# A change to a kernel

A Trainium2 kernel in raw Bass. Each change is traced through the code before it is run; then its result is given, and at the end why.

## The inputs

From the reference program:

~~~python
D_MODEL = 1024
BATCH = 1
SEQ = 1024
DEPTH = 1
BRANCH_WIDTH = D_MODEL // 2
N_BRANCHES = 3
GM_CHUNK = 128
GM_GROUPS = 8
GM_GROUP_DIM = BRANCH_WIDTH // GM_GROUPS
DN_HEADS = 4
DN_HEAD_DIM = BRANCH_WIDTH // DN_HEADS
DN_CHUNK = 64
CONV_WIDTH = 4
SB_HEADS = 8
SB_HEAD_DIM = BRANCH_WIDTH // SB_HEADS
SB_BLOCK = 128
D_FF = 4 * D_MODEL
NORM_EPS = 1e-6
PROJ_SIZES = (BRANCH_WIDTH, BRANCH_WIDTH, BRANCH_WIDTH, BRANCH_WIDTH, BRANCH_WIDTH, BRANCH_WIDTH, DN_HEADS, DN_HEADS, BRANCH_WIDTH, BRANCH_WIDTH, BRANCH_WIDTH, N_BRANCHES * D_MODEL)
P_IN = 9 * BRANCH_WIDTH + 2 * DN_HEADS + N_BRANCHES * D_MODEL
kernel_name = "hybrid_gated_gmlp_deltanet_stickbreaking"
_drawn_inputs = setup_inputs
def setup_inputs(seed: int = 0) -> dict:
    key = jax.random.key(seed)
    ks = jax.random.split(key, 16)
    f32 = jnp.float32
    nrm = lambda k, shp: jax.random.normal(k, shp, f32)
    x = nrm(ks[0], (BATCH, SEQ, D_MODEL))
    norm_g = 1.0 + 0.05 * nrm(ks[1], (DEPTH, 4, D_MODEL))
    w_in = nrm(ks[2], (DEPTH, D_MODEL, P_IN)) * D_MODEL ** -0.5
    b_in = 0.01 * nrm(ks[3], (DEPTH, P_IN))
    sgu_ln_g = 1.0 + 0.05 * nrm(ks[4], (DEPTH, BRANCH_WIDTH))
    sgu_ln_b = 0.01 * nrm(ks[5], (DEPTH, BRANCH_WIDTH))
    w_spatial = nrm(ks[6], (DEPTH, GM_GROUPS, GM_CHUNK, GM_CHUNK)) * GM_CHUNK ** -0.5
    b_spatial = 1.0 + 0.05 * nrm(ks[7], (DEPTH, GM_GROUPS, GM_CHUNK))
    conv_w = nrm(ks[8], (DEPTH, CONV_WIDTH, 3 * BRANCH_WIDTH)) * CONV_WIDTH ** -0.5
    a_log = jnp.log(jax.random.uniform(ks[9], (DEPTH, DN_HEADS), f32, 1.0, 16.0))
    dt = jnp.exp(jax.random.uniform(ks[10], (DEPTH, DN_HEADS), f32, float(np.log(1e-3)), float(np.log(1e-1))))
    dt_bias = dt + jnp.log(-jnp.expm1(-dt))
    dn_norm_g = 1.0 + 0.05 * nrm(ks[11], (DEPTH, DN_HEAD_DIM))
    w_branch = nrm(ks[12], (DEPTH, N_BRANCHES, BRANCH_WIDTH, D_MODEL)) * BRANCH_WIDTH ** -0.5
    w_out = nrm(ks[13], (DEPTH, D_MODEL, D_MODEL)) * D_MODEL ** -0.5
    w_ff1 = nrm(ks[14], (DEPTH, D_MODEL, D_FF)) * D_MODEL ** -0.5
    w_ff2 = nrm(ks[15], (DEPTH, D_FF, D_MODEL)) * D_FF ** -0.5
    return {"x": x, "norm_g": norm_g, "w_in": w_in, "b_in": b_in,
            "sgu_ln_g": sgu_ln_g, "sgu_ln_b": sgu_ln_b, "w_spatial": w_spatial, "b_spatial": b_spatial,
            "conv_w": conv_w, "a_log": a_log, "dt_bias": dt_bias, "dn_norm_g": dn_norm_g,
            "w_branch": w_branch, "w_out": w_out, "w_ff1": w_ff1, "w_ff2": w_ff2}
def setup_inputs(seed=0):
    import zlib
    import numpy as np
    out = dict(_drawn_inputs(seed))
    spreads = {}
    factors = {'b_in': 4.605, 'sgu_ln_g': 4.056, 'sgu_ln_b': 8.0, 'b_spatial': 2.834, 'dn_norm_g': 2.815}
    for name, (base, spread) in spreads.items():
        noise = np.random.default_rng([zlib.crc32(name.encode()), seed]).standard_normal(out[name].shape)
        drawn = base * np.exp(spread * noise) if base else spread * noise
        out[name] = jnp.asarray(drawn.astype(out[name].dtype))
    for name, factor in factors.items():
        out[name] = (out[name] * factor).astype(out[name].dtype)
    return out
~~~

## The kernel

This version passes the check below. Parts that the changes do not touch are left out, as marked.

~~~python
import concourse.bass as bass
from concourse import mybir
from contextlib import ExitStack
import numpy as np
P = 128
D = 1024
S = 1024
KT = D // P
HALF = 512
BW = 512
EPS = 1e-6
NCH = S // P
# ... lines 13 to 31 left out
C_ID, C_UPI, C_UPS, C_LOI, C_LEV = 0, 1, 2, 3, 4
N_LEV = 7
N_CONST = C_LEV + N_LEV
V_NORM = 0
V_BIN = V_NORM + 32
V_LNG = V_BIN + 60
V_LNB = V_LNG + 4
V_CONV = V_LNB + 4
V_DNG = V_CONV + 48
# ... lines 41 to 43 left out
V_BSP = V_BBD + 8
N_COLS = V_BSP + 4 * P
def hybrid_decoder_layer(nc, xT, w_stream, w_bd, w_spT, cols_in, consts_in, outT):
# ... lines 47 to 51 left out
    rowsT = nc.dram_tensor("decay_beta_rows", (2, 4, S), f32, kind="Internal").ap()
# ... lines 53 to 58 left out
    def sb(name, shape, dt=f32):
        return scope[0].enter_context(nc.sbuf_tensor(name, shape, dt))
    def sem(name):
        return top.enter_context(nc.semaphore(name))
    with top:
        consts = sb("consts", [P, N_CONST, P])
        cols = sb("cols", [P, N_COLS])
        ident = consts[:, C_ID, :]
        ones = sb("ones", [P, P])
        eps_tile = sb("eps", [P, 1])
# ... lines 69 to 75 stand in the diff
        act_hi = sb("act_hi", [P, KT, S], f32r)
        act_lo = sb("act_lo", [P, KT, S], f32r)
        bd_g = sb("bd_g", [P, 4, NCH])
        bd_beta = sb("bd_beta", [P, 4, NCH])
        bd_gc = sb("bd_gc", [P, 4, NCH])
        bd_egc = sb("bd_egc", [P, 4, NCH])
        same_block = [None] + [consts[:, C_LEV + lev - 1, :] for lev in range(1, N_LEV)]
# ... lines 83 to 92 left out
        with scope[0]:
# ... lines 94 to 103 left out
            bt = [sb(f"bt{s}", [P, 4, NCH]) for s in range(5)]
            bd_rows = sb("bd_rows", [4 * NCH, 2, P])
        scope[0] = ExitStack()
        with scope[0]:
            d_x = [sb(f"d_x{s}", [P, S]) for s in range(2)]
            d_z = sb("d_z", [P, S])
            d_q = sb("d_q", [P, S])
            d_gB = sb("d_gB", [P, NCH, P])
            d_bB = sb("d_bB", [P, NCH, P])
            d_eg = sb("d_eg", [P, NCH, P])
            d_dt = sb("d_dt", [P, NCH, P])
            d_at = sb("d_at", [P, NCH, P])
            d_qk = sb("d_qk", [P, NCH, P])
            d_kb = sb("d_kb", [P, NCH, P])
            d_kt = sb("d_kt", [P, NCH, P])
            d_vb = sb("d_vb", [P, NCH, P])
            d_TT = sb("d_TT", [P, NCH, P])
            d_out = sb("d_out", [P, NCH, P])
            d_wt = sb("d_wt", [P, NCH, P])
            d_r = [sb(f"d_r{s}", [P, S]) for s in range(2)]
            d_tail = sb("d_tail", [P, NCH])
            d_last = sb("d_last", [P, NCH])
            d_S = sb("d_S", [P, P])
# ... lines 127 to 137 stand in the diff
            a_vT = sb("a_vT", [P, S])
# ... lines 139 to 211 left out
        z_bank = [bank("z0"), bank("z1")]
        c_bank = bank("cumsum")
        o_bank = bank("attn_out")
        d_bank = [bank("dn0"), bank("dn1")]
        y_bank = [o_bank, c_bank]
        x_bank = [z_bank[0], o_bank]
        ones_set, cols_loaded = sem("ones_set"), sem("cols_loaded")
# ... lines 219 to 234 left out
        gw_load, gu_load = sem("gw_load"), sem("gu_load")
# ... lines 236 to 242 stand in the diff
        dn_eg, dn_min = sem("dn_eg"), sem("dn_min")
# ... lines 244 to 250 stand in the diff
        z_ready, b_ready, keep_ready, p_ready, a_raw, a_ready = (
# ... lines 252 to 254 left out
        y_stored = [sem(f"y_stored{T}") for T in range(2)]
# ... lines 256 to 278 left out
        t_scl, t_sum, t_hi, t_lo = dn_scan_mm, dn_scan_ev, g_turned, g_bias
        TSCL0, TSUM0, THI0, TLO0 = 64, 60, 8, 8
# ... lines 281 to 287 stand in the diff
        ev_a, ev_d = bank_read
# ... lines 289 to 299 left out
        def load_weights(sp, n, s, back=0):
# ... lines 301 to 356 left out
        def take_projection(act, n, s, hf, func, shift=0):
# ... lines 358 to 361 left out
            nc.scalar.activation(stage[s][:, HALF * hf:HALF * hf + HALF], g_bank[hf][:], func,
                                 bias=cols[:, ds(V_BIN + 2 * (n + shift) + s, 1)]).then_inc(bank_read[hf], 1)
        def store_projection(sp, n, s, early=False, shift=0):
# ... lines 365 to 372 left out
        def sp_block(sp, n, s, early=False):
# ... lines 374 to 462 left out
        def oldest(x):
# ... lines 464 to 475 stand in the diff
        def halves(lev, g):
            t = whole(d_T[lev % 2], slice(4 * g, 4 * g + 4))
            return t[:, 0:256], t[:, 256:512]
        def next_order(lev, g, high):
            t = whole(d_T[(lev + 1) % 2], slice(4 * g, 4 * g + 4))
            if lev == N_LEV - 1:
                return t.rearrange("p (n two i) -> p n two i", two=2, i=64)[:, :, high, :]
            return t.rearrange("p (b h two i) -> p h b two i", b=2, two=2, i=2 ** lev)[:, :, :, high, :]
        def as_next(t, lev):
            if lev == N_LEV - 1:
                return t.rearrange("p (n i) -> p n i", i=64)
            return t.rearrange("p (h b i) -> p h b i", b=2, i=2 ** lev)
        def high_weights(lev, g):
            return d_B[:, 512 * (lev % 2) + 256 * g:512 * (lev % 2) + 256 * g + 256]
# ... lines 490 to 502 stand in the diff
            near = [block_of(v % NBK)[3] / HALF for v in range(X, X + LEAD + 1) if v < 4 * NBK]
# ... lines 504 to 650 left out
        def _(sp):
# ... lines 652 to 718 left out
            for s in range(2):
# ... lines 720 to 727 stand in the diff
                sp.dma_start(g_v[:, 2 * r:2 * r + 2, :], pT[ROW_V[r]:ROW_V[r] + 2].rearrange("k p s -> p k s")).then_inc(g_load[r], 16)
            def store_head(h):
                sp.wait_ge(dn_out, 2 * h + 2)
                sp.dma_start(yT[4 + h], d_o).then_inc(dn_yst, 16)
            sp.wait_ge(rows_stored, 16)
            load_rows(0)
            sp.wait_ge(dn_conv, 12)
# ... lines 735 to 963 left out
        def _(act):
# ... lines 965 to 972 left out
            for hf in range(2):
                t = slice(HALF * hf, HALF * hf + HALF)
                for k in range(KT):
# ... lines 976 to 982 left out
                    if k == 0:
                        nc.scalar.activation(sum0[:, t], x_sb[:, k, t], ACT.Square).then_inc(x_sq, 1)
                    else:
# ... lines 986 to 988 left out
                        nc.scalar.activation(sq0[c % 2][:], x_sb[:, k, t], ACT.Square).then_inc(x_sq, 1)
                    if (hf, k) == (0, 0):
# ... lines 991 to 997 stand in the diff
            nc.scalar.activation(wbd_parts[:], ident[:, None, :].broadcast_to([P, KT, P]), ACT.Copy, scale=0.0).then_inc(wbd_zero, 1)
            act.wait_ge(wbd_zero, 1)
            nc.scalar.activation(wbd_parts[:, :, 0:8], wbd[:], ACT.Copy).then_inc(small, 1)
            def normal_upper(k):
                act.wait_ge(ht_ready, k + 1)
                nc.scalar.activation(act_hi[:, k, :], h_t[k % 2][:], ACT.Copy).then_inc(ht_hi, 1)
# ... lines 1004 to 1071 left out
            def beside():
# ... lines 1073 to 1096 stand in the diff
            for j in range(3):
                silu(0, j)
# ... lines 1099 to 1109 stand in the diff
                for x, name in enumerate(DN_STAGES):
                    for g in range(2):
                        c = slice(4 * g, 4 * g + 4)
                        p3 = d_bank[g][:].rearrange("p (n c) -> p n c", c=P)
                        if name[0] == "x":
# ... lines 1115 to 1128 stand in the diff
                    if n == 0:
                        act.wait_ge(dn_z, 16 * i + 16)
                        nc.scalar.activation(d_z[:], d_z[:], ACT.Silu).then_inc(dn_zsilu, 1)
# ... lines 1132 to 1143 stand in the diff
                    if n == 3:
# ... lines 1145 to 1157 stand in the diff
            for b in range(4):
# ... lines 1159 to 1161 left out
                nc.scalar.activation(g_sq[b % 2][:], g_v[:, b, :], ACT.Square).then_inc(g_squared, 1)
# ... lines 1163 to 1398 left out
        def _(pe):
# ... lines 1400 to 1491 left out
            def turn(Y):
# ... lines 1493 to 1528 left out
            def beside():
                pe_beside(pe, b)
            def chunk(t, n):
                return t[:, P * n:P * n + P]
# ... lines 1533 to 1552 stand in the diff
                            pe.wait_ge(dn_x[g], N_LEV * i + 1)
# ... lines 1554 to 1557 left out
                        for j in range(2 if name[0] in "xy" else 0):
                            q, o = 2 * g + j, d_bank[g][:, P * j:P * j + P]
                            if name[0] == "x":
                                lev, of = int(name[1:]), slice(P * j, P * j + P)
                                low, high = halves(lev, g)
                                nc.tensor.transpose(o, high[:, of], ident)
                                last = nc.tensor.matmul(x_bank[g][:, of], high_weights(lev, g)[:, of], low[:, of],
                                                        start=True, stop=True)
                            else:
                                last = nc.tensor.matmul(o, d_TT[:, q, :], d_X[:, q, :], start=True, stop=True)
                        for m in range(0 if name[0] in "xy" else 4):
# ... lines 1569 to 1618 stand in the diff
            def channel_sums(of):
                for hf in range(2):
                    nc.tensor.matmul(d_bank[hf][:], ones[:], of[:, HALF * hf:HALF * hf + HALF], start=True, stop=True).then_inc(g_total, 1)
# ... lines 1622 to 1754 left out
        def _(dve):
# ... lines 1756 to 1814 left out
            for hf in range(2):
                dve.wait_ge(bd_mm, hf + 1)
# ... lines 1817 to 1823 stand in the diff
                nc.vector.tensor_tensor(t, t, turned_at.rearrange("p (n c) -> p n c", c=P), ALU.add).then_inc(lev_made, 1)
            for lev in range(1, N_LEV):
                dve.wait_ge(lev_made, LMADE0 + 2 + lev)
                nc.vector.tensor_tensor(same_block[lev], same_block[lev], same_block[lev - 1] if lev > 1 else ident, ALU.add).then_inc(lev_made, 1)
            dve.wait_ge(bd_mm, 3)
            nc.vector.tensor_tensor(bd[:], c_bank[:, 0:64].rearrange("p (n c) -> p n c", c=8),
# ... lines 1830 to 1834 left out
            nc.vector.scalar_tensor_tensor(bt[1][:], bt[0][:], -1.0, bt[0][:], ALU.mult, ALU.min).then_inc(small, 1)
            dve.wait_ge(small, 9)
            nc.vector.scalar_tensor_tensor(bt[0][:], bt[0][:], 0.0, bt[2][:], ALU.max, ALU.add).then_inc(small, 1)
            dve.wait_ge(small, 10)
            nc.vector.scalar_tensor_tensor(bd_g[:], bt[0][:], -1.0, bt[3][:], ALU.mult, ALU.mult).then_inc(small, 1)
            split_lo(dve, N_SB, 0)
# ... lines 1841 to 1847 stand in the diff
            end_phase(dve, 1)
            nc.vector.memset(a_floor[:, 0:S - P], 0.0).then_inc(masks_set, 1)
            nc.vector.tensor_copy(a_floor[:, S - P:S], up_incl).then_inc(masks_set, 1)
            nc.vector.tensor_tensor(a_past[:], lo_incl, ident, ALU.subtract).then_inc(masks_set, 1)
# ... lines 1852 to 1854 left out
            for j in range(3):
                nc.vector.memset(d_in[j][:, 0:3], 0.0).then_inc(dn_dve, 1)
            dve.wait_ge(masks_set, 7)
# ... lines 1858 to 1870 stand in the diff
                X, u = divmod(Y, 2)
# ... lines 1872 to 1899 left out
            for X in range(-LEAD, 4 * NBK + 2):
# ... lines 1901 to 1913 left out
                    dve_beside(dve, b, lag=4)
# ... lines 1915 to 1926 stand in the diff
            def per_row(t, h, c):
                return t[:, h, c][:, :, None].broadcast_to([P, c.stop - c.start, P])
            def mask(m, n=4):
                return m[:, None, :].broadcast_to([P, n, P])
            local = [3]
            def chained(ins):
                local[0] += 1
# ... lines 1934 to 1987 stand in the diff
                            nc.vector.tensor_tensor(d_at[:, c, :], p3, d_at[:, c, :], ALU.mult).then_inc(dn_taken[g], 1)
# ... lines 1989 to 2000 stand in the diff
                                part = below.rearrange("p (m h b i) -> p b m h i", m=4, b=2, i=2)[:, r]
                                one = ident.rearrange("p (h b i) -> p b h i", b=2, i=2)[:, r, None].broadcast_to([P, 4, 32, 2])
                                last = nc.vector.tensor_tensor(out, part, one, ALU.add)
                            last.then_inc(dn_x[g], 1)
                        if name[0] == "x":
                            nc.vector.tensor_tensor(d_X[:, 2 * g:2 * g + 2, :], x_bank[g][:, 0:256].rearrange("p (n c) -> p n c", c=P), mask(same_block[int(name[1:])], 2), ALU.mult).then_inc(dn_x[g], 1)
                        if name[0] == "y":
                            lev = int(name[1:])
                            nc.vector.tensor_tensor(next_order(lev, g, 0), as_next(halves(lev, g)[0], lev), as_next(d_bank[g][:, 0:256], lev),
                                                    ALU.subtract).then_inc(dn_taken[g], 1)
                            if g and lev == 1 and i:
                                scale_head(i - 1)
                            if g and lev == 2 and i:
                                gate_head(i - 1)
# ... lines 2015 to 2026 stand in the diff
                            nc.vector.tensor_copy(d_S[:], z_bank[0][:, P:2 * P]).then_inc(dn_scan_ev, 1)
                        else:
                            dve.wait_ge(dn_scan_ev, 15 * i + 2 * n)
                            nc.vector.scalar_tensor_tensor(d_S[:], d_S[:], d_last[:, n:n + 1], z_bank[0][:, P:2 * P],
                                                           ALU.mult, ALU.add).then_inc(dn_scan_ev, 1)
                    if nxt:
                        if n == 0:
# ... lines 2034 to 2050 stand in the diff
            end_phase(dve, 3)
            b8 = Beside(PAIR_SG, SG_SLOTS, (ACT.Identity,) * 4)
            dve.wait_ge(g_load[0], 32)
            nc.vector.tensor_tensor(g_sum[:], g_v[:, 0, :], g_v[:, 1, :], ALU.add).then_inc(g_added, 1)
# ... lines 2055 to 2090 left out
            for b in range(4):
# ... lines 2092 to 2099 left out
                for hf in range(2):
                    t = slice(HALF * hf, HALF * hf + HALF)
                    dve.wait_ge(g_mixed, 2 * b + hf + 1)
                    bias = cols[:, None, V_BSP + P * b:V_BSP + P * b + P].broadcast_to([P, 4, P])
# ... lines 2104 to 2434 left out
        @block.gpsimd
# ... lines 2436 to 2444 stand in the diff
                        if lev == 1:
                            pool.wait_ge(dn_taken[g], 1 + dn_use(i, DN_STAGES.index("gram")))
                        elif lev > 2:
# ... lines 2448 to 2459 stand in the diff
def kernel(x, norm_g, w_in, b_in, sgu_ln_g, sgu_ln_b, w_spatial, b_spatial, conv_w, a_log, dt_bias, dn_norm_g,
# ... lines 2461 to 2490 left out
    cols = np.concatenate([
# ... lines 2492 to 2514 left out
~~~

## The check

Each version is built for the chip and then run in the instruction-level simulator with its race detector on. The run must end, and the outputs must be finite and agree with the reference within bounds. A version can fail by a data race, a semaphore race, a deadlock, NaN or inf, wrong values, a read of memory that it has not written, or a refusal by the build. The simulator fills memory that was never written with NaN and refuses most reads of bytes that still belong to an earlier tile. The race detector takes semaphore waits and drains, with what follows from them, as order. Queue order serves between TensorE's matmuls and transposes, except in the row-tile case below; on another engine it does not order a compute instruction's write after an earlier compute instruction's read, whatever the distance. It also counts as data races, when nothing orders them, two engines on one PSUM bank and 32-partition quadrant, reads included; two matmuls from different row tiles of one tiling mode into one bank and quadrant; and two Pool instructions in which different Q7 cores both read or both write the same 16 partitions, the cores being counted from each operand's start partition. A wait on an engine's compute instruction covers its earlier compute instructions. Most reads of SBUF or PSUM bytes last written under another tensor's name are refused, padding included.

## Change 1, to the kernel above

~~~diff
--- before.py
+++ after.py
@@ -69,7 +69,7 @@
         eps = eps_tile[:]
         up_incl, up_strict, lo_incl = consts[:, C_UPI, :], consts[:, C_UPS, :], consts[:, C_LOI, :]
         bd_sub = sb("bd_sub", [P, 4, NCH])
-        sb("to_next_line", [P, 16])
+        eps_ss = sb("eps_ss", [P, 16])[:, 0:1]
         w_raw = [sb(f"w_raw{s}", [P, KT * P]) for s in range(2)]
         w_hi = [sb(f"w_hi{s}", [P, KT, P], f32r) for s in range(2)]
         w_lo = [sb(f"w_lo{s}", [P, KT, P], f32r) for s in range(2)]
@@ -127,11 +127,17 @@
             d_vn = sb("d_vn", [P, P])
             d_T = [rstd0[:].rearrange("p (n c) -> p n c", c=P), sb("d_T1", [P, NCH, P])[:]]
             d_X = sb("d_X", [P, 4, P])
-            sb("kept_attention", [P, 408])
+            one_left = sb("one_left", [P, P])
+            d_R = sb("d_R", [P, P])
+            d_ss, d_len, d_s, d_sub = (sb(n, [P, NCH]) for n in ("d_ss", "d_len", "d_s", "d_sub"))
+            sb("kept_attention", [P, 408 - 2 * P - 4 * NCH])
             d_in = [sb(f"d_in{s}", [P, 3 + S]) for s in range(3)]
             d_x.append(sb("d_x2", [P, S]))
         d_B = d_bB[:].rearrange("p n c -> p (n c)")
         d_o = d_out[:].rearrange("p n c -> p (n c)")
+        d_k = [d_x[1][:], d_kb[:].rearrange("p n c -> p (n c)")]
+        d_f = d_wt[:].rearrange("p n c -> p (n c)")
+        d_q2, d_kT = d_r[0], d_r[1][:].rearrange("p (n c) -> p n c", c=P)
         scope[0] = ExitStack()
         with scope[0]:
             a_q, a_k = [sb("a_q0", [P, S])], [sb("a_k0", [P, S])]
@@ -236,7 +242,7 @@
         small = sem("small")
         bd_mm, wbd_zero, bdT_ready = sem("bd_mm"), sem("wbd_zero"), sem("bdT_ready")
         dn_loaded, dn_conv, dn_silu, dn_sq = sem("dn_loaded"), sem("dn_conv"), sem("dn_silu"), sem("dn_sq")
-        dn_zsilu, dn_osq, dn_ks, dn_qs = (sem(n) for n in ("dn_zsilu", "dn_osq", "dn_ks", "dn_qs"))
+        dn_zsilu, dn_osq, dn_kS, dn_R = (sem(n) for n in ("dn_zsilu", "dn_osq", "dn_kS", "dn_R"))
         dn_prod = [sem(f"dn_prod{g}") for g in range(2)]
         dn_taken = [sem(f"dn_taken{g}") for g in range(2)]
         dn_dve, dn_out = sem("dn_dve"), sem("dn_out")
@@ -244,7 +250,7 @@
         dn_x, dn_b = ([sem(f"{n}{g}") for g in range(2)] for n in ("dn_x", "dn_b"))
         lev_turned, lev_made, LMADE0, dn_sub = ones_set, cols_loaded, 16, x_root
         dn_scan_mm, dn_scan_ev = sem("dn_scan_mm"), sem("dn_scan_ev")
-        dn_root, dn_oroot, dn_yst = sem("dn_root"), sem("dn_oroot"), sem("dn_yst")
+        dn_norm, dn_oroot, dn_yst = sem("dn_norm"), sem("dn_oroot"), sem("dn_yst")
         dn_z, dn_q = sem("dn_z"), sem("dn_q")
         rows_stored, dn_rows = sem("rows_stored"), sem("dn_rows")
         vT_loaded, at_loaded, at_vt, at_v = sem("vT_loaded"), sem("at_loaded"), sem("at_vt"), sem("at_v")
@@ -281,7 +287,7 @@
         f_st, FST0 = [at_loaded, vT_loaded], (128, 64)
         ev_st, EST0, su_st, SST0 = dn_b, 24, g_load, 32
         h_sum, HSUM0 = g_scaled, 4
-        r_ld, RLD0 = [dn_loaded, dn_z, dn_rows, gu_load], (192, 64, 128, 32)
+        r_ld, RLD0 = [dn_loaded, dn_z, dn_rows, gu_load], (192, 64, 64, 32)
         w_ld, WLD0 = [raw_loaded[0], yc_ld[0], raw_loaded[1], yc_ld[1]], (16 * 64, 16, 16 * 64, 16)
         old_ld, old_st, OLD0, old_sum, OLDSUM0 = yc_ld[2], yc_ld[3], 16, masks_set, 7
         c_up, c_low, CUP0 = hi_ready[0], lo_ready[0], 64
@@ -464,12 +470,12 @@
             return BLOCKS[x][1] == 0
         LAST_OF = [max(x for x in range(NBK) if BLOCKS[x][0] == p) for p in range(len(ORDER))]
         RAWS = [2 * sum(newest(v) for v in range(x)) for x in range(NBK + 1)]
-        DN_STAGES = ["gram", "qk", "kT", "vT"]
+        DN_STAGES = ["gram", "qk", "vT"]
         for lev in range(1, N_LEV):
             DN_STAGES += [f"x{lev}", f"y{lev}"]
-        DN_STAGES += ["turn", "w"]
+        DN_STAGES += ["turn"]
         NDS = len(DN_STAGES)
-        DN_USES = NDS + 3
+        DN_USES = NDS + 2
         TAPS_AT = [[], [0], [1], [2, 3], [4, 5], [6, 7], [8, 9]]
         def split_columns(t, lev, high):
             return t.rearrange("p (b two i) -> p b two i", two=2, i=2 ** lev)[:, :, high, :]
@@ -490,13 +496,21 @@
         def whole(t, c):
             return t[:, c, :].rearrange("p n c -> p (n c)")
         DN_FUNCS = (ACT.Identity, ACT.Gelu, ACT.Identity) * 4
-        DN_PRO = [11, 2, 6]
-        DN_HEAD = [2, 3, 1, 2, 1, 2, 1, 5] + [0, 3.2] * (NDS - 5) + [0, 1.5] + [1.5] * (2 * NCH) + [5]
+        DN_PRO = [11, 8]
+        DN_HEAD = [2, 3, 1, 3, 2, 5] + [0, 3.3] * (NDS - 4) + [0, 3] + [1.05] * (3 * NCH) + [5]
         DN_SLOTS = DN_PRO + DN_HEAD * 4
         def dn_use(i, x):
-            return 2 + DN_USES * i + x + 1
+            return 1 + DN_USES * i + x + 1
         def o_use(i):
-            return dn_use(i, NDS + 2 if i < 3 else NDS)
+            return dn_use(i, NDS + 1 if i < 3 else NDS)
+        def kT_use(h):
+            return dn_use(h - 1, NDS) if h else 1
+        def summed(h):
+            return 2 if h == 0 else 3 + 5 * (h - 1) + 2
+        def norm_made(h):
+            return 3 if h == 0 else 3 + 5 * (h - 1) + 4
+        def weighed(h, half):
+            return 3 + 5 * h + (3, 5)[half] if h < 3 else 3 + 5 * h + 1 + half
         SG_SLOTS = [26, 8, 8, 8] + [9.75] * 8
         AT_SLOTS = [0.0, 4.0, 0.0, 6.0]
         for X in range(4 * NBK):
@@ -720,8 +734,7 @@
                 sp.wait_ge(stored[s], 1 + 16 * PAIR_DN)
             end_phase(sp, 2)
             def load_rows(h):
-                for r, rows in enumerate((d_gB, d_bB)):
-                    sp.dma_start(rows[:].rearrange("p n c -> p (n c)"), rowsT[r, h][None, :].broadcast_to([P, S])).then_inc(dn_rows, 16)
+                sp.dma_start(d_gB[:].rearrange("p n c -> p (n c)"), rowsT[0, h][None, :].broadcast_to([P, S])).then_inc(dn_rows, 16)
             def load_z(h):
                 sp.dma_start(d_z[:], pT[ROW_DZ + h]).then_inc(dn_z, 16)
             def load_v(r):
@@ -991,7 +1004,7 @@
                         first_hi(act, 1, 0)
                     if hf and k in (4, 5):
                         split_hi(act, 1, k - 4, free=True)
-            act.wait_ge(ones_set, 2)
+            act.wait_ge(ones_set, 3)
             root0(0)
             root0(1)
             act.wait_ge(loaded, 32)
@@ -1073,24 +1086,36 @@
                 act_beside(act, b)
             def silu(h, j):
                 act.wait_ge(dn_conv, 12 * h + 4 * j + 4)
-                nc.scalar.activation(d_x[j][:], d_x[j][:], ACT.Silu).then_inc(dn_silu, 1)
-                if j < 2 and h:
-                    act.wait_ge(dn_silu, 3 * h + j + 1)
-                    nc.scalar.activation(d_r[j][:], d_x[j][:], ACT.Square).then_inc(dn_sq, 1)
+                x = d_k[h % 2] if j == 1 else d_x[j][:]
+                nc.scalar.activation(x, x, ACT.Silu).then_inc(dn_silu, 1)
+            def take_keys(h):
+                if h == 0:
+                    for T in range(2):
+                        act.wait_ge(y_stored[T], 1 + 16 * 4)
+                for g in range(2):
+                    c = slice(4 * g, 4 * g + 4)
+                    p3 = d_bank[g][:].rearrange("p (n c) -> p n c", c=P)
+                    act.wait_ge(dn_prod[g], kT_use(h))
+                    nc.scalar.activation(d_at[:, c, :], p3, ACT.Square).then_inc(dn_sq, 1)
+                    nc.scalar.activation(d_kT[:, c, :], p3, ACT.Copy).then_inc(dn_taken[g], 1)
+            def key_norms(h):
+                act.wait_ge(dn_norm, summed(h))
+                nc.scalar.activation(d_ss[:], d_ss[:], ACT.Ln, bias=eps).then_inc(dn_sq, 1)
+                act.wait_ge(dn_sq, 3 * h + 3)
+                nc.scalar.activation(d_len[:], d_ss[:], ACT.Exp, scale=0.5)
+                nc.scalar.activation(d_ss[:], d_ss[:], ACT.Exp, scale=-1.0).then_inc(dn_eg, 1)
             def inverse_root(out, use, scale, done):
                 for g in range(2):
                     act.wait_ge(dn_prod[g], use)
-                    nc.scalar.activation(out[:, HALF * g:HALF * g + HALF], d_bank[g][:], ACT.Ln, scale=scale, bias=eps).then_inc(dn_taken[g], 1)
+                    nc.scalar.activation(out[:, HALF * g:HALF * g + HALF], d_bank[g][:], ACT.Ln, scale=scale, bias=eps_ss).then_inc(dn_taken[g], 1)
                 for g in range(2):
                     act.wait_ge(dn_taken[g], 1 + use)
                 nc.scalar.activation(out, out, ACT.Exp, scale=-0.5).then_inc(done, 1)
-            def root_of(h, j):
-                inverse_root(d_r[j][:], dn_use(h - 1, NDS + j) if h else 1 + j, 1.0, dn_root)
             def decay(h):
                 act.wait_ge(dn_min, h + 1)
                 nc.scalar.activation(d_dt[:], d_dt[:], ACT.Exp).then_inc(dn_eg, 1)
                 if h:
-                    act.wait_ge(dn_q, 2 * h)
+                    act.wait_ge(dn_q, 3 * h)
                 nc.scalar.activation(d_eg[:], d_gB[:], ACT.Exp).then_inc(dn_eg, 1)
             def tail(h):
                 nc.scalar.activation(d_tail[:], d_tail[:], ACT.Exp).then_inc(dn_eg, 1)
@@ -1099,11 +1124,10 @@
             exp_ln_tables()
             nc.scalar.activation(bd_sub[:], bd_g[:], ACT.Exp).then_inc(dn_sub, 1)
             beside()
-            root_of(0, 0)
-            beside()
-            root_of(0, 1)
+            take_keys(0)
             decay(0)
             tail(0)
+            key_norms(0)
             beside()
             for i in range(4):
                 nxt = i < 3
@@ -1115,14 +1139,14 @@
                             lev = int(name[1:])
                             act.wait_ge(*((dn_taken[g], 1 + dn_use(i, x - 1)) if lev > 1 else (dn_x[g], N_LEV * i + 1)))
                             nc.scalar.activation(next_order(lev, g, 1), as_next(halves(lev, g)[1], lev), ACT.Copy)
-                        if name[0] == "x" or name in ("turn", "w"):
+                        if name[0] == "x" or name == "turn":
                             act.wait_ge(dn_prod[g], dn_use(i, x))
+                        if name == "qk" and g == 0:
+                            nc.scalar.activation(d_q2[:], d_x[0][:], ACT.Square, scale=P * EPS ** 0.5).then_inc(dn_q, 1)
                         if name[0] == "x":
                             nc.scalar.activation(d_TT[:, 2 * g:2 * g + 2, :], p3[:, 0:2, :], ACT.Copy).then_inc(dn_taken[g], 1)
                         elif name == "turn":
                             nc.scalar.activation(d_TT[:, c, :], p3, ACT.Copy).then_inc(dn_taken[g], 1)
-                        elif name == "w":
-                            nc.scalar.activation(d_wt[:, c, :], p3, ACT.Copy, scale=-1.0).then_inc(dn_taken[g], 1)
                         beside()
                 for n in range(NCH):
                     beside()
@@ -1132,12 +1156,13 @@
                     if nxt:
                         if n < 3:
                             silu(i + 1, n)
-                        if n in (3, 4):
-                            root_of(i + 1, n - 3)
+                        if n == 3:
+                            take_keys(i + 1)
                         if n == 5:
                             decay(i + 1)
                         if n == 6:
                             tail(i + 1)
+                            key_norms(i + 1)
                     if n == 2:
                         exp_ln_tables()
                     beside()
@@ -1145,13 +1170,14 @@
                         act.wait_ge(dn_scan_mm, 16 * i + 8)
                         if i:
                             act.wait_ge(dn_yst, 1 + 16 * i)
-                        nc.scalar.activation(d_kb[:, 0:4, :].rearrange("p n c -> p (n c)"), z_bank[1][:], ACT.Square).then_inc(dn_osq, 1)
+                        nc.scalar.activation(d_f[:, 0:HALF], z_bank[1][:], ACT.Square).then_inc(dn_osq, 1)
                         nc.scalar.activation(d_o[:, 0:HALF], z_bank[1][:], ACT.Copy)
+                    beside()
                 act.wait_ge(dn_scan_mm, 16 * i + 16)
-                nc.scalar.activation(d_kb[:, 4:8, :].rearrange("p n c -> p (n c)"), c_bank[:], ACT.Square).then_inc(dn_osq, 1)
+                nc.scalar.activation(d_f[:, HALF:S], c_bank[:], ACT.Square).then_inc(dn_osq, 1)
                 nc.scalar.activation(d_o[:, HALF:S], c_bank[:], ACT.Copy)
                 beside()
-                inverse_root(d_wt[:].rearrange("p n c -> p (n c)"), o_use(i), 1.0 / P, dn_oroot)
+                inverse_root(d_f, o_use(i), 1.0 / P, dn_oroot)
             end_phase(act, 3)
             b8 = Beside(PAIR_SG, SG_SLOTS, (ACT.Identity,) * 4)
             act_beside(act, b8)
@@ -1533,20 +1559,24 @@
             def squares_sum(g, sq, use):
                 pe.wait_ge(dn_taken[g], use)
                 nc.tensor.matmul(d_bank[g][:], ones[:], sq[:, HALF * g:HALF * g + HALF], start=True, stop=True).then_inc(dn_prod[g], 1)
-            for j in range(2):
-                beside()
-                pe.wait_ge(dn_sq, j + 1)
+            def turn_keys(h):
+                pe.wait_ge(dn_silu, 3 * h + 2)
                 for g in range(2):
-                    squares_sum(g, d_r[j], 1 + j)
+                    pe.wait_ge(dn_taken[g], kT_use(h))
+                    for m in range(4):
+                        last = nc.tensor.transpose(d_bank[g][:, P * m:P * m + P], chunk(d_k[h % 2], 4 * g + m), ident)
+                    last.then_inc(dn_prod[g], 1)
+            def from_left(h):
+                pe.wait_ge(dn_norm, norm_made(h))
+                nc.tensor.matmul(z_bank[1][:, 0:NCH], one_left[:], d_s[:], start=True, stop=True).then_inc(dn_kS, 1)
             beside()
+            turn_keys(0)
+            beside()
+            from_left(0)
             for i in range(4):
                 for x, name in enumerate(DN_STAGES):
                     for g in range(2):
                         pe.wait_ge(dn_taken[g], dn_use(i, x))
-                        if name == "gram":
-                            pe.wait_ge(dn_ks, i + 1)
-                        if name == "qk":
-                            pe.wait_ge(dn_qs, i + 1)
                         if name == "vT":
                             pe.wait_ge(dn_silu, 3 * i + 3)
                         if name == "x1":
@@ -1569,50 +1599,46 @@
                             n = 4 * g + m
                             o = d_bank[g][:, P * m:P * m + P]
                             if name == "gram":
-                                last = nc.tensor.matmul(o, chunk(d_x[1], n), chunk(d_x[1], n), start=True, stop=True)
+                                last = nc.tensor.matmul(o, chunk(d_k[i % 2], n), chunk(d_k[i % 2], n), start=True, stop=True)
                             elif name == "qk":
-                                last = nc.tensor.matmul(o, chunk(d_x[1], n), chunk(d_q, n), start=True, stop=True)
-                            elif name == "kT":
-                                last = nc.tensor.transpose(o, chunk(d_x[1], n), ident)
+                                last = nc.tensor.matmul(o, chunk(d_k[i % 2], n), chunk(d_x[0], n), start=True, stop=True)
                             elif name == "vT":
                                 last = nc.tensor.transpose(o, chunk(d_x[2], n), ident)
-                            elif name == "turn":
+                            else:
                                 last = nc.tensor.transpose(o, d_T[N_LEV % 2][:, n, :], ident)
-                            else:
-                                last = nc.tensor.matmul(o, d_kb[:, n, :], d_TT[:, n, :], start=True, stop=True)
                         last.then_inc(dn_prod[g], 1)
                         beside()
                 for n in range(NCH):
                     o = (z_bank[1] if n < 4 else c_bank)[:, P * (n % 4):P * (n % 4) + P]
-                    if n == 1:
-                        pe.wait_ge(dn_q, 2 * i + 2)
-                        for g in range(2):
-                            pe.wait_ge(dn_taken[g], 1 + dn_use(i, NDS - 1))
                     if n:
                         pe.wait_ge(dn_scan_ev, 15 * i + 2 * n)
+                        nc.tensor.matmul(z_bank[0][:, 2 * P:3 * P], chunk(d_k[i % 2], n), d_S[:], start=True, stop=True).then_inc(dn_kS, 1)
+                        if n == 1:
+                            pe.wait_ge(dn_q, 3 * i + 3)
                         nc.tensor.matmul(o, d_S[:], chunk(d_q, n), start=True, stop=False)
-                    last = nc.tensor.matmul(z_bank[0][:, 0:P], d_TT[:, n, :], d_vb[:, n, :], start=True, stop=(n == 0))
+                    beside()
+                    if n % 4 == 0:
+                        pe.wait_ge(dn_taken[n // 4], 1 + dn_use(i, NDS - 1))
                     if n:
-                        last = nc.tensor.matmul(z_bank[0][:, 0:P], d_wt[:, n, :], d_S[:], start=False, stop=True)
-                    last.then_inc(dn_scan_mm, 1)
+                        pe.wait_ge(dn_R, 7 * i + n)
+                    nc.tensor.matmul(z_bank[0][:, 0:P], d_TT[:, n, :], d_R[:] if n else d_vb[:, 0, :], start=True, stop=True).then_inc(dn_scan_mm, 1)
                     beside()
                     pe.wait_ge(dn_scan_ev, 15 * i + 2 * n + 1)
                     last = nc.tensor.matmul(o, d_vn[:], d_qk[:, n, :], start=(n == 0), stop=True)
                     if n < NCH - 1:
                         last = nc.tensor.matmul(z_bank[0][:, P:2 * P], d_kt[:, n, :], d_vn[:], start=True, stop=True)
                     last.then_inc(dn_scan_mm, 1)
-                    if n in (2, 4) and i < 3:
-                        j = n // 2 - 1
-                        pe.wait_ge(dn_sq, 2 * i + 2 + j + 1)
-                        for g in range(2):
-                            squares_sum(g, d_r[j], dn_use(i, NDS + j))
+                    if n == 2 and i < 3:
+                        turn_keys(i + 1)
                     if n == 6:
-                        pe.wait_ge(dn_osq, 2 * i + 1)
-                        squares_sum(0, d_kb[:].rearrange("p n c -> p (n c)"), o_use(i))
+                        pe.wait_ge(dn_norm, weighed(i, 0))
+                        squares_sum(0, d_f, o_use(i))
                     beside()
                 beside()
-                pe.wait_ge(dn_osq, 2 * i + 2)
-                squares_sum(1, d_kb[:].rearrange("p n c -> p (n c)"), o_use(i))
+                pe.wait_ge(dn_norm, weighed(i, 1))
+                squares_sum(1, d_f, o_use(i))
+                if i < 3:
+                    from_left(i + 1)
             leave_phase(pe)
             b8 = Beside(PAIR_SG, SG_SLOTS, (ACT.Identity,) * 4)
             pe_beside(pe, b8)
@@ -1817,7 +1843,7 @@
                 nc.vector.tensor_copy(bdT[:, HALF * hf:HALF * hf + HALF], z_bank[hf][0:16, :]).then_inc(bdT_ready, 1)
             for s in range(2):
                 split_lo(dve, N_SB - 1, s)
-            dve.wait_ge(lev_turned, 3)
+            dve.wait_ge(lev_turned, 4)
             nc.vector.tensor_scalar(below_pair, z_bank[0][:, 0:P], -1.0, None, ALU.mult).then_inc(lev_made, 1)
             for v, o, turned_at in ((0, 4, z_bank[0][:, 0:4 * P]), (4, 2, z_bank[1][:, 2 * P:4 * P])):
                 t = consts[:, C_LEV + v:C_LEV + v + o, :]
@@ -1841,7 +1867,7 @@
             dve.wait_ge(bd_mm, 4)
             nc.vector.tensor_copy(bd_gc[:].rearrange("p h n -> p (h n)"), z_bank[1][:, 0:32]).then_inc(small, 1)
             dve.wait_ge(small, 13)
-            nc.vector.tensor_tensor(bd_egc[:], bt[4][:], bd_beta[:], ALU.mult).then_inc(small, 1)
+            nc.vector.tensor_scalar(bd_egc[:], bt[4][:], -1.0, None, ALU.mult).then_inc(small, 1)
             dve.wait_ge(bd_mm, 5)
             nc.vector.tensor_copy(bd_rows[:], c_bank[0:4 * NCH, 0:2 * P].rearrange("p (r c) -> p r c", c=P)).then_inc(small, 1)
             split_lo(dve, N_SB, 1)
@@ -1858,13 +1884,16 @@
             dve.wait_ge(dn_dve, 3)
             def convolve(h, k):
                 j, tap = divmod(k, 4)
+                x = d_k[h % 2] if j == 1 else d_x[j][:]
                 w = cols[:, V_CONV + 16 * j + 4 * h + 3 - tap:V_CONV + 16 * j + 4 * h + 4 - tap]
                 if tap == 0:
                     dve.wait_ge(dn_loaded, 48 * h + 48)
-                    nc.vector.tensor_scalar(d_x[j][:], d_in[j][:, 3:3 + S], w, None, ALU.mult).then_inc(dn_conv, 1)
+                    if h and j == 0:
+                        dve.wait_ge(dn_q, 3 * h)
+                    nc.vector.tensor_scalar(x, d_in[j][:, 3:3 + S], w, None, ALU.mult).then_inc(dn_conv, 1)
                 else:
                     dve.wait_ge(dn_conv, 12 * h + k)
-                    nc.vector.scalar_tensor_tensor(d_x[j][:], d_in[j][:, 3 - tap:3 - tap + S], w, d_x[j][:],
+                    nc.vector.scalar_tensor_tensor(x, d_in[j][:, 3 - tap:3 - tap + S], w, x,
                                                    ALU.mult, ALU.add).then_inc(dn_conv, 1)
             b = Beside(PAIR_AT, AT_SLOTS, (ACT.Identity,) * 8)
             def product_of_later(Y):
@@ -1915,12 +1944,6 @@
                 if 3 * NBK < X <= 4 * NBK:
                     convolve(0, X - 3 * NBK - 1)
             end_phase(dve, 2)
-            for j in range(2):
-                dve.wait_ge(dn_silu, j + 1)
-                if j:
-                    for T in range(2):
-                        dve.wait_ge(y_stored[T], 1 + 16 * 4)
-                nc.vector.tensor_tensor(d_r[j][:], d_x[j][:], d_x[j][:], ALU.mult).then_inc(dn_sq, 1)
             b = Beside(PAIR_DN, DN_SLOTS, DN_FUNCS)
             def beside():
                 dve_beside(dve, b, lag=4)
@@ -1934,54 +1957,59 @@
                 ins.then_inc(dn_dve, 1)
                 dve.wait_ge(dn_dve, local[0])
             def differences(h):
-                dve.wait_ge(dn_rows, 32 * h + 32)
+                dve.wait_ge(dn_rows, 16 * h + 16)
                 chained(nc.vector.tensor_tensor(d_dt[:], d_gB[:], per_row(bd_gc, h, slice(0, NCH)), ALU.subtract))
             def limited(h):
                 chained(nc.vector.tensor_copy(d_tail[:], d_dt[:, :, P - 1]))
                 nc.vector.tensor_scalar(d_dt[:], d_dt[:], 0.0, None, ALU.min).then_inc(dn_min, 1)
-            def scale_k(h):
-                dve.wait_ge(dn_root, 2 * h + 2)
-                nc.vector.scalar_tensor_tensor(d_x[1][:], d_x[1][:], 1.0, d_r[1][:], ALU.mult, ALU.mult).then_inc(dn_ks, 1)
-            def scale_q(h):
+            def key_sums(h):
+                for g in range(2):
+                    dve.wait_ge(dn_sq, 3 * h + g + 1)
+                    nc.vector.tensor_reduce(d_ss[:, 4 * g:4 * g + 4], d_at[:, 4 * g:4 * g + 4, :], mybir.AxisListType.X, ALU.add).then_inc(dn_norm, 1)
+            def key_factors(h):
+                dve.wait_ge(dn_eg, 4 * h + 4)
                 if h:
-                    dve.wait_ge(dn_scan_mm, 16 * h)
-                nc.vector.scalar_tensor_tensor(d_q[:], d_x[0][:], P ** -0.5, d_r[0][:], ALU.mult, ALU.mult).then_inc(dn_qs, 1)
+                    dve.wait_ge(dn_scan_ev, 15 * h)
+                nc.vector.tensor_tensor(d_s[:], d_ss[:], bd_beta[:, h, :], ALU.mult).then_inc(dn_norm, 1)
+                dve.wait_ge(dn_norm, norm_made(h))
+            def weigh_squares(h, half):
+                t = slice(HALF * half, HALF * half + HALF)
+                dve.wait_ge(dn_osq, 2 * h + half + 1)
+                nc.vector.tensor_tensor(d_f[:, t], d_f[:, t], d_q2[:, t], ALU.add).then_inc(dn_norm, 1)
             def decay_part(h):
-                dve.wait_ge(dn_eg, 3 * h + 1)
+                dve.wait_ge(dn_eg, 4 * h + 1)
                 chained(nc.vector.tensor_tensor(d_dt[:], d_dt[:], mask(up_incl, NCH), ALU.mult))
-            def decay_beta(h):
-                chained(nc.vector.tensor_tensor(d_at[:], d_bB[:], d_dt[:], ALU.mult))
+            def decay_norm(h):
+                chained(nc.vector.tensor_tensor(d_at[:], d_dt[:], d_s[:, :, None].broadcast_to([P, NCH, P]), ALU.mult))
             def strict_part(h):
                 chained(nc.vector.tensor_tensor(d_at[:], d_at[:], mask(up_strict, NCH), ALU.mult))
-                dve.wait_ge(dn_eg, 3 * h + 3)
+                dve.wait_ge(dn_eg, 4 * h + 3)
                 chained(nc.vector.tensor_copy(d_last[:], d_eg[:, :, P - 1]))
             def scale_head(h):
                 dve.wait_ge(dn_oroot, h + 1)
-                nc.vector.scalar_tensor_tensor(d_o, d_o, cols[:, V_DNG:V_DNG + 1], d_wt[:].rearrange("p n c -> p (n c)"),
-                                               ALU.mult, ALU.mult).then_inc(dn_out, 1)
+                nc.vector.scalar_tensor_tensor(d_o, d_o, cols[:, V_DNG:V_DNG + 1], d_f, ALU.mult, ALU.mult).then_inc(dn_out, 1)
             def gate_head(h):
                 dve.wait_ge(dn_out, 2 * h + 1)
                 dve.wait_ge(dn_zsilu, h + 1)
                 nc.vector.tensor_tensor(d_o, d_o, d_z[:], ALU.mult).then_inc(dn_out, 1)
             differences(0)
             limited(0)
+            chained(nc.vector.tensor_tensor(one_left[:], up_strict, same_block[1], ALU.mult))
             dve.wait_ge(dn_sub, 3)
-            chained(nc.vector.tensor_tensor(bd_sub[:], bd_sub[:], bd_beta[:], ALU.mult))
             beside()
-            beside()
-            scale_k(0)
+            key_sums(0)
             decay_part(0)
-            decay_beta(0)
+            key_factors(0)
+            decay_norm(0)
             beside()
             strict_part(0)
-            scale_q(0)
             for i in range(4):
                 nxt = i < 3
                 for x, name in enumerate(DN_STAGES):
                     for g in range(2):
                         c = slice(4 * g, 4 * g + 4)
                         p3 = d_bank[g][:].rearrange("p (n c) -> p n c", c=P)
-                        if name in ("gram", "qk", "kT", "vT") or name[0] in "xy":
+                        if name in ("gram", "qk", "vT") or name[0] in "xy":
                             dve.wait_ge(dn_prod[g], dn_use(i, x))
                         if name == "gram":
                             nc.vector.tensor_tensor(d_TT[:, c, :], p3, mask(below_pair), ALU.mult)
@@ -1989,12 +2017,14 @@
                         elif name == "qk":
                             nc.vector.tensor_tensor(d_qk[:, c, :], p3, d_dt[:, c, :], ALU.mult).then_inc(dn_taken[g], 1)
                             dve.wait_ge(dn_taken[g], 1 + dn_use(i, x))
-                            chained(nc.vector.tensor_tensor(d_TT[:, c, :], d_TT[:, c, :], per_row(bd_sub, i, c), ALU.mult))
-                        elif name == "kT":
-                            nc.vector.tensor_tensor(d_kb[:, c, :], p3, per_row(bd_egc, i, c), ALU.mult)
-                            nc.vector.tensor_tensor(d_kt[:, c, :], p3, d_tail[:, c, None].broadcast_to([P, 4, P]), ALU.mult).then_inc(dn_taken[g], 1)
+                            if g == 0:
+                                dve.wait_ge(dn_kS, 8 * i + 1)
+                                chained(nc.vector.tensor_tensor(d_sub[:], z_bank[1][:, 0:NCH], bd_sub[:, i, :], ALU.mult))
+                            chained(nc.vector.tensor_tensor(d_TT[:, c, :], d_TT[:, c, :], d_sub[:, c, None].broadcast_to([P, 4, P]), ALU.mult))
+                            dve.wait_ge(dn_taken[g], 1 + kT_use(i))
+                            nc.vector.tensor_tensor(d_kt[:, c, :], d_kT[:, c, :], d_tail[:, c, None].broadcast_to([P, 4, P]), ALU.mult)
                         elif name == "vT":
-                            nc.vector.tensor_tensor(d_vb[:, c, :], p3, per_row(bd_beta, i, c), ALU.mult).then_inc(dn_taken[g], 1)
+                            nc.vector.tensor_tensor(d_vb[:, c, :], p3, d_len[:, c, None].broadcast_to([P, 4, P]), ALU.mult).then_inc(dn_taken[g], 1)
                             first, below = whole(d_T[1], c), whole(d_TT, c)
                             for r in range(2):
                                 out = first[:, 256 * r:256 * r + 256].rearrange("p (m h i) -> p m h i", m=4, i=2)
@@ -2015,12 +2045,17 @@
                             if g and nxt:
                                 for k in TAPS_AT[lev]:
                                     convolve(i + 1, k)
-                        if g and nxt and name in ("turn", "w"):
-                            convolve(i + 1, 10 if name == "turn" else 11)
+                        if nxt and name == "turn":
+                            convolve(i + 1, 10 + g)
                         beside()
                 for n in range(NCH):
+                    if n:
+                        dve.wait_ge(dn_kS, 8 * i + 1 + n)
+                        nc.vector.scalar_tensor_tensor(d_R[:], z_bank[0][:, 2 * P:3 * P], bd_egc[:, i, n:n + 1], d_vb[:, n, :],
+                                                       ALU.mult, ALU.add).then_inc(dn_R, 1)
+                    beside()
                     dve.wait_ge(dn_scan_mm, 16 * i + 2 * n + 1)
-                    nc.vector.tensor_copy(d_vn[:], z_bank[0][:, 0:P]).then_inc(dn_scan_ev, 1)
+                    nc.vector.tensor_scalar(d_vn[:], z_bank[0][:, 0:P], d_s[:, n:n + 1], None, ALU.mult).then_inc(dn_scan_ev, 1)
                     if n < NCH - 1:
                         dve.wait_ge(dn_scan_mm, 16 * i + 2 * n + 2)
                         if n == 0:
@@ -2034,17 +2069,21 @@
                             differences(i + 1)
                         if n == 1:
                             limited(i + 1)
-                        if n == 5:
-                            scale_k(i + 1)
+                        if n == 4:
+                            key_sums(i + 1)
+                    if n == 5:
+                        weigh_squares(i, 0)
+                    if nxt:
                         if n == 6:
                             decay_part(i + 1)
                         if n == 7:
-                            decay_beta(i + 1)
+                            key_factors(i + 1)
+                            decay_norm(i + 1)
                     beside()
                     beside()
                 beside()
+                weigh_squares(i, 1)
                 if nxt:
-                    scale_q(i + 1)
                     strict_part(i + 1)
             scale_head(3)
             gate_head(3)
@@ -2436,9 +2475,15 @@
         def _(pool):
             nc.gpsimd.memset(ones[:], 1.0).then_inc(ones_set, 1)
             nc.gpsimd.memset(eps, EPS).then_inc(ones_set, 1)
+            nc.gpsimd.memset(eps_ss, P * EPS * EPS).then_inc(ones_set, 1)
             end_phase(pool, 1)
             end_phase(pool, 2)
             for i in range(4):
+                pool.wait_ge(dn_eg, 4 * i + 2)
+                pool.wait_ge(dn_silu, 3 * i + 1)
+                if i:
+                    pool.wait_ge(dn_scan_mm, 16 * i)
+                nc.gpsimd.tensor_tensor(d_q[:], d_x[0][:], d_eg[:].rearrange("p n c -> p (n c)"), ALU.mult).then_inc(dn_q, 2)
                 for lev in range(1, N_LEV):
                     for g in range(2):
                         c = slice(4 * g, 4 * g + 4)
@@ -2448,12 +2493,6 @@
                             pool.wait_ge(dn_prod[g], dn_use(i, DN_STAGES.index(f"x{lev - 2}")))
                         nc.gpsimd.tensor_copy(high_weights(lev, g).rearrange("p (b i) -> p b i", i=2 ** lev),
                                               split_columns(whole(d_at, c), lev, 1)).then_inc(dn_b[g], 1)
-                    if lev == 1:
-                        for g in range(2):
-                            c = slice(4 * g, 4 * g + 4)
-                            q3 = d_q[:, HALF * g:HALF * g + HALF].rearrange("p (n c) -> p n c", c=P)
-                            pool.wait_ge(dn_prod[g], dn_use(i, DN_STAGES.index("qk")))
-                            nc.gpsimd.tensor_tensor(q3, q3, d_eg[:, c, :], ALU.mult).then_inc(dn_q, 1)
             end_phase(pool, 3)
             pool.wait_ge(gw_load, 32)
             nc.gpsimd.tensor_tensor(g_w[:], g_w[:], up_incl[:, None, :].broadcast_to([P, 8, P]), ALU.mult).then_inc(g_masked, 1)
~~~

### Trace

1. Hunks in order.
 - `eps_ss` replaces a 16-column pad. The kept-attention pad of 408 columns becomes `one_left`, `d_R`, four [P,8] tiles and 120 columns.
 - Aliases appear: `d_k` (d_x[1]/d_kb), `d_f` (d_wt), `d_q2` (d_r[0]), `d_kT` (d_r[1]).
 - Semaphores `dn_kS`, `dn_R`, `dn_norm` replace old ones. `RLD0` for dn_rows goes 128 to 64.
 - The stages lose kT and w, and use counts are redefined. `load_rows` sends one row.
 - ACT: `ones_set` 3, new `silu`, `take_keys`, `key_norms`, Square into d_q2, d_f in place of d_kb.
 - PE: `turn_keys`, `from_left`, a scan with k·S and d_R.
 - DVE: `lev_turned` 4, negated bd_egc, `convolve` on d_k, `key_sums`, `key_factors`, `weigh_squares`, d_sub, scan operands.
 - Pool: third memset, and d_q product once a head with `dn_q` +2.

2. Space: 128+128+4·8+120 = 408 columns, so the later d_in addresses stay put. `eps_ss` keeps the 16 columns of the old pad. No growth.

3. `ones_set`: Pool adds 3 and PE adds its turn under the alias `lev_turned`. ACT waits 3, DVE waits 4 = 3+1. Could PE's increment stand in for a memset at ACT's wait of 3? PE's turn increment is in lines left out. DVE's 4 needs all four. Nothing printed opens a fault.

4. Bank uses: NDS = 3+12+1 = 16 and DN_USES = 18. Keys of head 0 take use 1, and gram of head 0 takes dn_use(0,0) = 2. Head 0's turn stage has use 17, keys of head 1 dn_use(0,16) = 18, the output sum dn_use(0,17) = 19, gram of head 1 dn_use(1,0) = 20. Head 3 has no next keys, so o_use(3) = dn_use(3,16) = 72. Each use gets one dn_prod and one dn_taken increment per bank. The sequence has no gap.

5. `dn_norm`: head 0's key_sums gives 2 and key_factors 3. In trip 0, n=4 gives 5 = summed(1), n=5 gives 6 = weighed(0,0), n=7 gives 7 = norm_made(1), and the last weigh gives 8 = weighed(0,1). Trip 2 ends at 18; trip 3 gives 19 and 20, matching `3 + 5*h + 1 + half`. These agree.

6. Others: `dn_eg` has 4 a head, in ACT order dt Exp, eg Exp, tail, key_norms; waits 4h+1, 4i+2, 4h+3, 4h+4 fit. `dn_sq` has 3 a head. `dn_kS` has 1 from `from_left` and 7 from the scan, so 8i+1 and 8i+1+n fit. `dn_R` 7i+n fits. `dn_q` is 1 from ACT plus 2 from Pool; every wait is for a full 3, so their mutual order is irrelevant. `dn_rows` ends at 64, as RLD0 says.

7. Is there a cycle at start? PE turn_keys(0) needs silu 2, ACT take_keys(0) needs prod 1, DVE key_sums needs dn_sq, ACT key_norms needs summed(0)=2, DVE key_factors needs dn_eg 4, PE from_left needs norm 3. DVE's d_dt and limited come before, giving `dn_min`. In the scan, PE n=1 needs dn_scan_ev 15i+2; DVE n=0 gives vn and d_S. PE then makes kS, DVE makes d_R, PE multiplies. It advances.

8. `d_q`: Pool overwrites it after `dn_scan_mm` 16i, which covers PE's last head reads. It reads d_eg after dn_eg 4i+2 and d_x[0] after silu 3i+1. ACT rewrites d_eg only after dn_q 3h, and convolve rewrites d_x[0] after dn_q 3h. Both are ordered.

9. `d_q2`: ACT's new Square for head i follows inverse_root of head i-1, whose PE sum waited `weighed(i-1,1)`, DVE's last d_q2 read. Ordered. `d_f`: scale_head(i-1) reads it, and ACT's next write waits dn_yst 16i, downstream of that read. Ordered.

10. z_bank[1] columns 0:8: from_left(i+1) waits norm_made(i+1), which follows ACT's key_norms(i+1) at n=6. The z_bank[1] copy to d_o stands under `if n == 3:`; `weigh_squares(i, 0)` at n=5 needs its Square. DVE reads the columns after dn_kS 8i+1, and PE reuses the bank after later dn_taken waits. No fault is shown.

11. The y_stored wait moved from DVE to ACT. Does DVE's d_dt, d_tail or one_left write now land on bytes a store still reads? The attention staging layout and `end_phase` are left out, so this is not decided.

12. `key_norms`, for h=0. `act.wait_ge(dn_norm, summed(h))` puts the Ln after DVE's sums. The Ln rewrites d_ss and increments dn_sq to 3. `act.wait_ge(dn_sq, 3 * h + 3)` orders both later readers after that write. Then come two adjacent instructions:
 `activation(d_len[:], d_ss[:], ACT.Exp, scale=0.5)` reads d_ss [P,8];
 `activation(d_ss[:], d_ss[:], ACT.Exp, scale=-1.0).then_inc(dn_eg, 1)` writes the same 8 columns.
 Does anything order the write after the first one's read? The first has no then_inc, and no wait or drain stands between. The dn_sq wait precedes both. The check says queue order on an engine other than TensorE does not order a write after an earlier read. The Trainium skill's ScalarE page (ScalarE: Activation LUTs) says back-to-back ACTIVATEs overlap by about 93 ns, so adjacency gives no completion. Both operands cover all 128 partitions and columns 0:8, so overlap is total.

13. Could the accesses be disjoint or the rule inapplicable? d_ss is one [P, NCH] tensor, sliced whole both times. The neighbouring code treats the same shape with care: in `limited`, `chained(... d_tail[:], d_dt[:, :, P - 1])` waits before d_dt is rewritten. Here no such wait exists. The pair recurs for h=1,2,3. This is an unordered write after read on every schedule.

14. Other new in-place work: `weigh_squares` updates d_f by one instruction; Square and Copy in take_keys both only read p3; d_TT is rescaled after the dn_taken wait; d_kT is read after 1+kT_use(i). The negative bd_egc is read with d_vb = v·|k|, and d_s = beta/|k| is applied to d_vn, which is consistent algebra. d_len and d_vb are in time: DVE waited dn_eg 4h+4 before using d_len, and that covers the d_len Exp.

15. Weighing: counts, uses and algebra close. Undecided is the left-out staging layout. The d_ss pair in `key_norms` is certain on every schedule and is met in head 0, before any output. The forecast is a data race on d_ss between the two ScalarE Exp instructions.

Verdict before the run: it fails with a data race (chance of passing: 9 in 100).

### Result

The version passed the check.

## Why change 1 passed

A near version failed with a data race:

~~~text
RaceCondition: Single-core race (core 0)
WRITE(d_s) without proper synchronization with prior op READ(d_s) which is DVE instruction #531, but this WRITE is only synchronized with DVE instructions through #530.
Prior Instruction I-16101 : DVE TensorScalarPtr wait:S[dn_scan_mm]>=15 out=[dt.float32@d_vn_set:[[128, 128], [1, 128]]] in=[dt.float32@z0_set:[[512, 128], [1, 128]], dt.float32@d_s_set+7:[[8, 128], [1, 1]]] op0=AluOpType.mult reverse0=False op1=AluOpType.bypass reverse1=False apply_transpose=False is_tensor_scalar_addr=False is_scalar_tensor_tensor=False is_tensor_tensor_scan=False negate_second_output=False  update:S[dn_scan_ev]++1
[cut]
~~~

From that version to this one:

~~~diff
--- before.py
+++ after.py
@@ -1969,4 +1969,6 @@
             def key_factors(h):
                 dve.wait_ge(dn_eg, 4 * h + 4)
+                if h:
+                    dve.wait_ge(dn_scan_ev, 15 * h)
                 nc.vector.tensor_tensor(d_s[:], d_ss[:], bd_beta[:, h, :], ALU.mult).then_inc(dn_norm, 1)
                 dve.wait_ge(dn_norm, norm_made(h))
~~~

The place where this change could most easily have broken is the reuse of `d_s`. For each head, the scan reads it in `nc.vector.tensor_scalar(d_vn[:], z_bank[0][:, 0:P], d_s[:, n:n + 1], ...)`. At n=7 the next head's `key_factors(i + 1)` overwrites all eight columns, on the same engine.

A head adds 2·7+1 = 15 to `dn_scan_ev`, and the last increment comes from the n=7 read itself. So `dve.wait_ge(dn_scan_ev, 15 * h)` covers that read. PE's read of `d_s` in `from_left` is covered by DVE's wait on `dn_kS` at `8 * i + 1`.

The near version lacked that wait. Its message names a `d_vn` instruction waiting for `dn_scan_mm`>=15, which is 2·7+1 in head 0, and reading `d_s_set+7`. The write was synchronized only through #530, while the read was #531. The deciding rule, that DVE queue order does not order a write after an earlier read, is in the check and in this message.

The `d_ss` pair in `key_norms` was accepted. The likely reason is that the second Exp itself reads the same bytes before writing them, in place on the same engine; no message shows this. Nothing here settles the chip, and no version with a wait between the two Exp instructions is shown.

The trace in hindsight. The forecast was wrong. Steps 12 and 13 turned the two Exp instructions on `d_ss` into a certain race. They applied the stated write-after-read rule to `nc.scalar.activation(d_ss[:], d_ss[:], ACT.Exp, scale=-1.0)` without asking whether an in-place instruction, whose own read covers the same columns, is treated alike. The printed code shows the in-place form; the rule's wording alone did not show the exemption, and the result shows only that the pair is accepted.

The real hazard was visited by no step. Step 14 mentioned `d_s` only for its algebra, and step 6 left out `dn_scan_ev` at 15h. The printed `if h:` with `dve.wait_ge(dn_scan_ev, 15 * h)` in `key_factors`, beside the `d_vn` read of `d_s[:, n:n + 1]`, would have shown both the risk and its closure.

Step 9 misquoted a wait: the code has `act.wait_ge(dn_yst, 1 + 16 * i)`, not 16i. Step 14 misstated `d_s`: after the Ln, `scale=-1.0` makes `d_ss` the inverse of the sum of squares, so `d_s` is beta/|k|² and not beta/|k|, which is what a `d_vb` of v·|k| needs. The stage, `dn_norm` and space counts recount correctly.

To carry over. When a per-head factor tile gains a late reader in a scan and is rewritten for the next head on the same engine, check that a wait or an explicit drain covers that last reader. Keep an in-place rewrite apart from a plain overwrite before calling its race certain.
